# A change to a kernel

A Trainium2 kernel in Tile for eight cores. Each change is traced through the code before it is run; then its result is given, and at the end why.

## The inputs

From the reference program:

~~~python
D_MODEL = 1024
BATCH = 1
SEQ = 512
DEPTH = 2
M_HEADS = 4
M_DH = D_MODEL // M_HEADS
M_W = M_HEADS * M_DH
M_CHUNK = 128
CONV_W = 4
POOL_WINDOWS = (2, 4, 8, 16)
POOL_GROUPS = 4
POOL_W = D_MODEL
POOL_G = POOL_W // POOL_GROUPS
A_HEADS = 8
A_DK = 64
A_DV = 2 * A_DK
A_QK_W = A_HEADS * 2 * A_DK
A_V_W = A_HEADS * A_DV
Q_BLOCK = 128
ROPE_THETA = 10000.0
N_BRANCH = 3
FF = -(-8 * D_MODEL // (3 * 256)) * 256
NORM_EPS = 1e-6
NEG_BIG = -1e30
SPLIT_SIZES = (M_W, M_W, M_W, M_W, M_HEADS, M_HEADS, POOL_W, A_QK_W, A_QK_W, A_V_W, N_BRANCH * D_MODEL)
N_IN = sum(SPLIT_SIZES)
kernel_name = "hybrid_mlstm_pool_diffattn_block"
_drawn_inputs = setup_float32
def setup_float32(seed: int = 0) -> dict:
    key = jax.random.key(0)
    ks = jax.random.split(key, 18)
    f32 = jnp.float32
    def nrm(k, shape, scale):
        return jax.random.normal(k, shape, f32) * scale
    x = nrm(ks[0], (BATCH, SEQ, D_MODEL), 1.0)
    g_mix = 1.0 + nrm(ks[1], (DEPTH, D_MODEL), 0.02)
    w_in = nrm(ks[2], (DEPTH, D_MODEL, N_IN), D_MODEL ** -0.5)
    b_i = nrm(ks[3], (DEPTH, M_HEADS), 0.1)
    b_f = jnp.linspace(3.0, 6.0, M_HEADS, dtype=f32)[None, :] + nrm(ks[4], (DEPTH, M_HEADS), 0.1)
    b_if = jnp.concatenate([b_i, b_f], axis=-1)
    conv_qk = nrm(ks[5], (DEPTH, CONV_W, 2 * M_W), CONV_W ** -0.5)
    w_m_out = nrm(ks[6], (DEPTH, M_W, D_MODEL), M_W ** -0.5)
    w_pool = nrm(ks[7], (DEPTH, POOL_GROUPS, POOL_G, POOL_G), POOL_G ** -0.5)
    pool_scale = 1.0 + nrm(ks[8], (DEPTH, POOL_W), 0.02)
    g_qk = 1.0 + nrm(ks[9], (DEPTH, 2, A_DK), 0.02)
    lam_p = nrm(ks[10], (DEPTH, 4, A_DK), 0.1)
    g_diff_head = 1.0 + nrm(ks[11], (DEPTH, A_DV), 0.02)
    w_diff_out = nrm(ks[12], (DEPTH, A_V_W, D_MODEL), A_V_W ** -0.5)
    w_out = nrm(ks[13], (DEPTH, D_MODEL, D_MODEL), D_MODEL ** -0.5)
    g_ffn = 1.0 + nrm(ks[14], (DEPTH, D_MODEL), 0.02)
    w_gate_up = nrm(ks[15], (DEPTH, D_MODEL, 2 * FF), D_MODEL ** -0.5)
    w_down = nrm(ks[16], (DEPTH, FF, D_MODEL), FF ** -0.5)
    return {"x": x, "g_mix": g_mix, "w_in": w_in, "b_if": b_if, "conv_qk": conv_qk,
            "w_m_out": w_m_out, "w_pool": w_pool, "pool_scale": pool_scale, "g_qk": g_qk,
            "lam_p": lam_p, "g_diff_head": g_diff_head, "w_diff_out": w_diff_out, "w_out": w_out,
            "g_ffn": g_ffn, "w_gate_up": w_gate_up, "w_down": w_down}
def setup_float32(seed=0):
    import zlib
    import numpy as np
    out = dict(_drawn_inputs(seed))
    spreads = {}
    factors = {'pool_scale': 4.774, 'g_qk': 3.693, 'g_diff_head': 5.014, 'g_ffn': 3.064}
    for name, (base, spread) in spreads.items():
        noise = np.random.default_rng([zlib.crc32(name.encode()), seed]).standard_normal(out[name].shape)
        drawn = base * np.exp(spread * noise) if base else spread * noise
        out[name] = __import__('jax').numpy.asarray(drawn.astype(out[name].dtype))
    for name, factor in factors.items():
        out[name] = (out[name] * factor).astype(out[name].dtype)
    return out
def setup_inputs():
    return {k: jnp.asarray(v).astype(jnp.bfloat16) for k, v in setup_float32(0).items()}
~~~

## The kernel

This version passes the check below. Parts that the changes do not touch are left out, as marked.

~~~python
import contextlib
import math
import numpy as np
import ml_dtypes
from concourse import mybir, bass
from concourse.replica_groups import get_hbm_peer
BF = mybir.dt.bfloat16
HF = mybir.dt.float16
F32 = mybir.dt.float32
I32 = mybir.dt.int32
ALU = mybir.AluOpType
ACTF = mybir.ActivationFunctionType
AX = mybir.AxisListType
D = 1024
S = 512
DEPTH = 2
FF = 2816
FC = FF // 8
EPS = 1e-6
NEG = -1e30
O_MQ, O_MK, O_MV, O_MO, O_IF, O_PU, O_AQ, O_AK, O_AV, O_G = (
    0, 1024, 2048, 3072, 4096, 4104, 5128, 6152, 7176, 8200)
FT = (128, 128, 96)
NH = 2
_z = (np.cos(np.pi * (np.arange(64) + 0.5) / 64) + 1) / 2
LG = [float(c) for c in np.polynomial.polynomial.polyfit(_z, np.log1p(_z), 3)]
HS = S // NH
NB = HS // 128
LEAD = (5.0, 5.0)
def input_shard_spec():
    all8 = ("core_a", "core_b", "hbm")
    return {
        "w_m_out": (None, None, all8),
        "w_diff_out": (None, None, all8),
        "w_out": (None, None, all8),
        "w_down": (None, None, all8),
        "w_pool": (None, ("core_a", "core_b"), None, "hbm"),
        "g_ffn": (None, all8),
        "pool_scale": (None, all8),
    }
def _consts():
    p = np.arange(128)
    ident = np.eye(128, dtype=np.float32)
# ... lines 44 to 49 left out
    half = 32
# ... lines 51 to 58 left out
    cs = np.concatenate([cos, sin], 1).astype(np.float16)
# ... lines 60 to 68 left out
class _Tile:
    def __init__(self, rec, pool, shape, dt, tag, bufs, name, psum):
        self.rec, self.pool, self.shape, self.dt, self.tag, self.bufs, self.name, self.psum = rec, pool, list(shape), dt, tag, bufs, name, psum
        self.real, self.hist, self.users = None, [], 0
        self.slot = (id(pool), tag)
        rec.cap[self.slot] = max(bufs, rec.cap.get(self.slot, 0))
    def get(self):
        if self.real is None:
            self.real = self.pool.tile(self.shape, self.dt, tag=self.tag, bufs=self.bufs, name=self.name)
        return self.real
# ... lines 79 to 91 left out
class _Ap:
    def __init__(self, base, chain, reg):
        self.base, self.chain, self.reg = base, chain, reg
    def get(self):
        v = self.base.get()
        for m, a, k in self.chain:
            v = getattr(v, m)(*a, **k)
        return v
    def __getitem__(self, idx):
        return _Ap(self.base, self.chain + (("__getitem__", (idx,), {}),), self.reg)
    def __getattr__(self, m):
        if m.startswith("_"):
            raise AttributeError(m)
        return lambda *a, **k: _Ap(self.base, self.chain + ((m, a, k),), self.reg)
    @property
    def cols(self):
        n = 1
        for lo, hi in self.reg[1:]:
            n *= hi - lo
        return n
    @property
    def bytes(self):
        return self.cols * (self.reg[0][1] - self.reg[0][0]) * (4 if self.base.dt == F32 else 2)
class _Op:
    __slots__ = ("i", "eng", "dur", "lat", "dma", "emit", "preds", "succs", "tiles", "cp", "start", "end", "left", "ready", "lead", "post", "inst")
class _Recorder:
    HOP = {"pe": 0.2, "dve": 0.13, "act": 0.145, "pool": 0.19, "sp": 0.0}
    SAME = {"pe": 0.024, "dve": 0.127, "act": 0.142, "pool": 0.12, "sp": 0.0}
    AHEAD = 1.0
    def __init__(self):
        self.ops, self.cap, self.lead = [], {}, 0.0
# ... lines 123 to 149 left out
    def schedule(self):
# ... lines 151 to 158 left out
        free = {e: 0.0 for e in engs}
# ... lines 160 to 172 left out
        while len(order) < n:
# ... lines 174 to 180 left out
            for e in engs:
# ... lines 182 to 184 left out
                while waiting[e]:
# ... lines 186 to 214 left out
                    for s in o.succs:
# ... lines 216 to 218 left out
                        q.left -= 1
                        if not q.left:
                            heapq.heappush(pend, (q.ready, q.i))
                    break
# ... lines 223 to 236 left out
        self.order = sorted(order, key=lambda o: (o.start, o.i))
        return max(o.end for o in ops)
    def emit(self, tc):
        last = []
        for o in self.order:
            o.inst = o.emit()
            if o.eng == "pe":
                last.append(o)
            elif o.eng == "sp" and o.start > 12.0 and not any(ops.eng != "sp" and o.start < ops.end + 0.3 for ops in (self.ops[p] for p in o.preds)):
                done = [p for p in last[-40:] if p.end <= o.start]
                if done:
                    tc.add_manual_dep(o.inst.ins, done[-1].inst.ins.name,
                                      mybir.DependencyInfo(mybir.DependencyClass.Sync, mybir.DependencyReason.SCHED_ONLY), reason="load in its turn")
class _Pool:
    def __init__(self, rec, pool, psum=False):
        self.rec, self.pool, self.psum, self.n = rec, pool, psum, 0
    def tile(self, shape, dt, tag=None, bufs=1, name=None):
        self.n += 1
        return _Tile(self.rec, self.pool, shape, dt, tag or f"{name}_{self.n}", bufs, name, self.psum)
def _real(v):
    return v.get() if isinstance(v, _Ap) else v
class _Engine:
    def __init__(self, rec, name, eng):
        self.rec, self.name, self.eng = rec, name, eng
    def cost(self, m, out, ins_, kw):
        n = out.cols
        if self.name == "act":
            return 0.055 + n * 0.00083 + (0.045 if m == "activation" else 0.0) + 0.045 * sum(isinstance(kw.get(k), _Ap) for k in ("scale", "bias"))
        if self.name == "pool":
            return 0.35 + 0.16 * n if m == "tensor_tensor" and n < 64 else 0.1 + n * 0.0022
        if self.name == "dve":
            if m == "reduce_max" or m == "reduce_sum":
                n = max(a.cols for a in ins_)
            if m == "tensor_tensor_scan":
                return 0.07 + n * 0.0021
            fast = not out.base.psum and not any(a.base.psum for a in ins_) and not (m.startswith("tensor_") and m in ("tensor_mul", "tensor_add", "tensor_sub", "tensor_tensor")) and m not in ("scalar_tensor_tensor", "reduce_max", "reduce_sum")
            return 0.067 + n * (0.00055 if fast else 0.00104)
        raise ValueError(self.name)
    def __getattr__(self, m):
        def call(*args, **kw):
            vals = list(args) + list(kw.values())
            out = kw["out"] if "out" in kw else args[0]
            outs = [out] + ([kw["accum_out"]] if "accum_out" in kw else [])
            ins_ = [v for v in vals if isinstance(v, _Ap) and not any(v is o for o in outs)]
            if any(v is out for v in (list(args[1:]) + [x for k, x in kw.items() if k != "out"])):
                ins_.append(out)
            dur = self.cost(m, out, ins_, kw) + (0.09 if "accum_out" in kw else 0.0)
            def emit():
                getattr(self.eng, m)(*[_real(a) for a in args], **{k: _real(v) for k, v in kw.items()})
            self.rec.add(self.name, dur, emit, ins_, outs)
        return call
class _Tensor:
    def __init__(self, rec, eng):
        self.rec, self.eng = rec, eng
    def transpose(self, out, in_, ident):
        f32 = in_.base.dt == F32
        self.rec.add("pe", 0.24 if f32 else 0.067, lambda: self.eng.transpose(_real(out), _real(in_), _real(ident)), [in_, ident], [out])
    def group(self, out, pairs, start=True, stop=True, unit=4):
        n = len(pairs)
        for c0 in range(0, n, unit):
            part = list(range(c0, min(n, c0 + unit)))
            f32 = pairs[c0][0].base.dt == F32
            cols = max(out.cols, 32)
            dur = len(part) * max(0.026, cols * 0.000513 * (4 if f32 else 1))
            def emit(part=part):
                for i in part:
                    r = self.eng.matmul(_real(out), lhsT=_real(pairs[i][0]), rhs=_real(pairs[i][1]), start=start and i == 0, stop=stop and i == n - 1)
                return r
            self.rec.add("pe", dur, emit, [a for i in part for a in pairs[i]], [out])
class _Sync:
    def __init__(self, rec, eng):
        self.rec, self.eng = rec, eng
    def dma_start(self, out, in_, slow=False):
        ap = out if isinstance(out, _Ap) else in_
        cost = max(0.02, ap.bytes / (180e3 if slow else 360e3))
        self.rec.add("sp", 0.4, lambda: self.eng.dma_start(out=_real(out), in_=_real(in_)), [in_], [out], lat=0.9, dma=cost, post=0.9)
class _Nc:
    def __init__(self, rec, nc):
        self.vector, self.scalar, self.gpsimd = (_Engine(rec, n, e) for n, e in (("dve", nc.vector), ("act", nc.scalar), ("pool", nc.gpsimd)))
        self.tensor, self.sync = _Tensor(rec, nc.tensor), _Sync(rec, nc.sync)
def kernel(tc, ins, outs):
# ... lines 318 to 330 left out
    with contextlib.ExitStack() as es:
        rec = _Recorder()
        cp, wp, rp, ap, ap2 = (_Pool(rec, es.enter_context(tc.sbuf_pool(name=n, bufs=1))) for n in ("const", "wts", "remote", "act", "act2"))
        pp = _Pool(rec, es.enter_context(tc.psum_pool(name="psum", bufs=1)), psum=True)
        nc = _Nc(rec, core)
        epsc = cp.tile([128, 1], F32, name="epsc")
        nc.vector.memset(epsc[:], math.log(2.0))
        lab = ["st"]
        def psum(tag, shape, dt=F32):
            tag = tag[:-1]
            return pp.tile(shape, dt, tag=tag, bufs={"mm": 5, "x": 3}[tag], name="ps_" + lab[0])
        R = {}
        for h in range(NH):
            for nms in (("o", "f0"), ("hm", "f1"), ("mg", "f2"), ("xa", "xb")):
                t = rp.tile([128, 8, HS], BF, name=f"r_{nms[0]}{h}")
                for nm in nms:
                    R[nm, h] = t
            for l in range(DEPTH):
                R["qk", l, h] = rp.tile([128, 3, HS], BF, name=f"r_qk{l}{h}")
            for nm in ("sa", "sb"):
                R[nm, h] = rp.tile([128, 8, NB], F32, name=f"r_{nm}{h}")
        kb = cp.tile([128, 640], BF, name="kb")
        x_sb = [wp.tile([128, NB, D], BF, tag=("w_wg", "w_wu")[h], name=f"x_sb{h}") for h in range(NH)]
        x_own = ap.tile([128, 4, 128], BF, name="x_own")
        kf = cp.tile([128, 512], F32, name="kf")
        cs16 = cp.tile([128, 2 * S], HF, name="cs16")
        band = cp.tile([128, 272], BF, name="band")
        vr = cp.tile([32, 128], BF, name="vr")
        cvr = cp.tile([8, 2, 128], BF, name="cvr")
        lamp = cp.tile([128, DEPTH, 4, 64], BF, name="lamp")
        bif = cp.tile([128, DEPTH, 8], BF, name="bif")
# ... lines 362 to 373 left out
        def small_loads():
            nc.sync.dma_start(out=lamp[:].rearrange("p l a b -> p (l a b)"),
                                in_=ins["lam_p"].rearrange("l a b -> (l a b)").unsqueeze(0).to_broadcast([128, DEPTH * 256]))
            nc.sync.dma_start(out=bif[:].rearrange("p l a -> p (l a)"),
                                in_=ins["b_if"].rearrange("l a -> (l a)").unsqueeze(0).to_broadcast([128, DEPTH * 8]))
            nc.sync.dma_start(out=vr[8:9, :], in_=ins["g_mix"][1:2, bass.ds(pid * 128, 128)])
            nc.sync.dma_start(out=vr[9:11, :], in_=ins["g_ffn"][:, :])
            nc.sync.dma_start(out=vr[11:13, :], in_=ins["pool_scale"][:, :])
            nc.sync.dma_start(out=vr[13:15, :], in_=ins["g_diff_head"][:, :])
        ident, maskb, perm, bones, onesb = (kb[:, i * 128:(i + 1) * 128] for i in range(5))
        identf, trif, onesf, pmask = (kf[:, i * 128:(i + 1) * 128] for i in range(4))
        cosf, sinf = cs16[:, 0:S], cs16[:, S:2 * S]
        W = [dict() for _ in range(DEPTH)]
        def wload(l, nm, shape, src, rearr=True):
            t = wp.tile(shape, BF, tag="w_" + nm, name=f"w_{nm}")
            nc.sync.dma_start(out=t[:], in_=src, slow=shape[2] <= 128)
            W[l][nm] = t
# ... lines 391 to 411 left out
        def load_layer_rest(l):
            wpt = wp.tile([128, 2, 128], BF, tag="w_wp", name="w_wp")
# ... lines 414 to 422 left out
            for i, n in enumerate(FT):
                t = wp.tile([128, 8, 128], BF, tag=f"w_dn{i}", name=f"w_dn{i}")
# ... lines 425 to 430 left out
        def bcast(dst, src, pat):
            def emit():
                s = cc.sems[sem_i[0]]
                sem_i[0] += 1
                inc = cc.remote_dma_broadcast_einops(dst.get(), src.get(), remote_sem=s, repeat=pat)
                cc.wait_inc(s, inc, acquire=[dst.get()])
            rec.add("pool", 0.1, emit, [src], [dst], lat=0.35, dma=max(0.05, src.bytes * 8 / 360e3), post=1.1)
        def to_peer(dst, src):
            def emit():
                s = cc.sems[sem_i[0]]
                sem_i[0] += 1
                n = 0
                for arm in tc.SwitchCoreId([mybir.EngineType.Pool], n=128):
                    peer = get_hbm_peer(arm.pa)
                    n = bin(peer.peer_dma_mask).count("1")
                    cc.remote_dma(dst.get(), src.get(), remote_sem=s, pid=peer.peer_pid,
                                  routing_id=peer.peer_routing_id, dma_engine_mask=peer.peer_dma_mask)
                cc.wait_inc(s, n, acquire=[dst.get()])
            rec.add("pool", 0.6, emit, [src], [dst], lat=0.35, dma=src.bytes / 430e3, post=1.1)
        def mmg(o, pairs, after=None, start=True, stop=True):
            nc.tensor.group(o, pairs, start, stop)
        vc = cp.tile([128, 64], F32, name="vc")
        tp = psum("x1", [128, 64], BF)
        lst = nc.tensor.transpose(tp[:, 0:8], vr[0:8, :], ident[0:8, 0:8])
        nc.vector.tensor_copy(vc[:, 0:8], tp[:, 0:8])
        tp = psum("x1", [128, 64], BF)
        nc.tensor.transpose(tp[:, 0:32], vr[:], ident[0:32, 0:32])
        nc.vector.tensor_copy(vc[:, 8:24], tp[:, 8:24])
        tp = psum("x1", [128, 64], BF)
        for ti in range(2):
            nc.tensor.transpose(tp[:, ti * 8:ti * 8 + 8], cvr[:, ti, :], ident[0:8, 0:8])
        nc.vector.tensor_copy(vc[:, 24:40], tp[:, 0:16])
        def vcol(i):
            return vc[:, i:i + 1]
        kfull = ap.tile([128, S], HF, name="kfull")
        qz = ap.tile([128, 2, S], HF, name="qz")
        ub = ap.tile([128, 2, S + 4], BF, name="ub")
        tok = ap.tile([128, 4, 258], BF, name="tok")
        Mb = ap.tile([128, S], F32, name="Mb")
        acol = ap.tile([128, 4], F32, name="acol")
        lfp = ap.tile([128, 5], F32, name="lfp")
        nc.gpsimd.memset(qz[:], 0.0)
        nc.gpsimd.memset(ub[:, :, 0:3], 0.0)
        nc.gpsimd.memset(tok[:, :, 256:258], 2.0)
        nc.gpsimd.memset(lfp[:], 0.0)
        T_AV, T_MV, T_PU = 0, 128, 256
        hT0 = [ap.tile([128, 8, HS], HF, name=f"hT0{h}") for h in range(NH)]
        vss0 = [ap.tile([128, NB], F32, name=f"vss0{h}") for h in range(NH)]
        lab[0] = "x0"
        for h in range(NH):
            for kp in range(4):
                tp = psum(f"mm{h}", [128, 2, HS], BF)
                for kk in range(2):
                    for b in range(NB):
                        k = 2 * kp + kk
                        nc.tensor.transpose(tp[:, kk, b * 128:(b + 1) * 128], x_sb[h][:, b, k * 128:(k + 1) * 128], ident)
                for kk in range(2):
                    k = 2 * kp + kk
                    if kk == 0:
                        nc.vector.tensor_scalar_mul(hT0[h][:, k, :], tp[:, kk, :], vcol(k))
                    else:
                        nc.scalar.activation(hT0[h][:, k, :], tp[:, kk, :], ACTF.Copy, scale=vcol(k))
            for b in range(NB):
                nc.scalar.activation(wp.tile([128, D], BF, tag="w_dn0", name="junk")[:], x_sb[h][:, b, :], ACTF.Square, accum_out=vss0[h][:, b:b + 1])
        lprod = ap2.tile([128, 2 * DEPTH, 64], F32, tag="f2k1", bufs=3, name="lprod")
        lv = lamp[:].rearrange("p l (a two) b -> p (l a) two b", two=2)
        lsum = cp.tile([128, 2 * DEPTH], F32, name="lsum")
        lexp = cp.tile([128, 2 * DEPTH], F32, name="lexp")
        nlam = cp.tile([128, DEPTH], F32, name="nlam")
        gdh = cp.tile([128, DEPTH], F32, name="gdh")
        def lam_prep():
            nc.vector.tensor_mul(lprod[:], lv[:, :, 0, :], lv[:, :, 1, :])
            nc.vector.reduce_sum(lsum[:], lprod[:], axis=AX.X)
            nc.scalar.activation(lexp[:], lsum[:], ACTF.Exp)
            for l in range(DEPTH):
                nc.vector.scalar_tensor_tensor(nlam[:, l:l + 1], in0=lexp[:, 2 * l + 1:2 * l + 2], scalar=-lam_init[l],
                                               in1=lexp[:, 2 * l:2 * l + 1], op0=ALU.add, op1=ALU.subtract)
                nc.vector.tensor_scalar_mul(gdh[:, l:l + 1], vcol(13 + l), 1.0 - lam_init[l])
        lam_prep()
        xres = [None] * NH
        def x_own_prep(h):
            lab[0] = "xown"
            tp = psum(f"x{h}", [128, HS], BF)
            for b in range(NB):
                nc.tensor.transpose(tp[:, b * 128:(b + 1) * 128], x_own[:, h * NB + b, :], ident)
            xres[h] = ap.tile([128, HS], F32, tag=f"xres{h}", bufs=2, name="xres")
            nc.vector.tensor_copy(xres[h][:], tp[:])
        L = [dict() for _ in range(DEPTH)]
        def T(h, tag, shape, dt=F32, bufs=1):
            return ap2.tile(shape, dt, tag=f"{tag}{h}", bufs=bufs, name=f"{tag}{h}")
        def layer_prep(l):
            st = L[l]
            cg = ap.tile([128, 2, S], HF, tag="cosg", bufs=2, name="cosg")
            sg = ap.tile([128, 2, S], HF, tag="sing", bufs=2, name="sing")
            eng = nc.vector
            for qk, sc in ((0, 0.125), (1, 1.0)):
                eng.tensor_scalar(cg[:, qk, :], cosf, vcol(16 + 2 * l + qk), sc, ALU.mult, ALU.mult)
                eng.tensor_scalar(sg[:, qk, :], sinf, vcol(20 + 2 * l + qk), sc, ALU.mult, ALU.mult)
            st["cg"], st["sg"] = cg, sg
            dg = ap.tile([128, 2, 4, 128], BF, tag="diag", bufs=1, name="diag")
            for ti in range(2):
                for j in range(4):
                    eng.tensor_scalar(dg[:, ti, j, :], ident, vcol(24 + 8 * ti + 4 * l + j), None, ALU.mult)
            st["dg"] = dg
            wif = ap.tile([128, 8, 2], BF, tag="wif", bufs=2, name="wif")
            if8 = W[l]["if8"]
            bi = ap.tile([128, 2], F32, tag="bi", bufs=2, name="bi")
# ... lines 538 to 541 left out
        def rsqrt(h, tag, v, n):
            y, t = T(h, tag + "y", [128, n]), T(h, tag + "t", [128, n])
            nc.vector.tensor_scalar(y[:].bitcast(I32), v.bitcast(I32), -0.5, float(0x5F1FFFF9), ALU.mult, ALU.add)
            for c0, c1 in ((-2.38924456, -0.703952253), (-3.0, -0.5)):
                nc.vector.tensor_mul(t[:], y[:], y[:])
                nc.vector.tensor_mul(t[:], t[:], v)
                nc.vector.tensor_scalar(t[:], t[:], c0, c1, ALU.add, ALU.mult)
                nc.vector.tensor_mul(y[:], y[:], t[:])
            return y
        def norm_scale(h, nm, ss=None):
            v = T(h, nm + "v", [128, NB])
            if ss is None:
                ssum = T(h, nm + "s", [128, NB])
                nc.vector.reduce_sum(ssum[:], R[nm, h][:].rearrange("p r b -> p b r"), axis=AX.X)
            else:
                ssum = ss
            nc.vector.tensor_scalar(v[:], ssum[:], 1.0 / D, EPS, ALU.mult, ALU.add)
            rc = rsqrt(h, nm, v[:], NB)
            rh = T(h, nm + "h", [128, NB], HF)
            nc.vector.tensor_copy(rh[:], rc[:])
            rbp = psum(f"x{h}", [128, HS])
            lst = None
            for b in range(NB):
                lst = mmg(rbp[:, b * 128:(b + 1) * 128], [(rh[:, b:b + 1].to_broadcast([128, 128]), ident)], after=lst)
            rb = T(h, nm + "b", [128, HS])
            nc.scalar.copy(rb[:], rbp[:])
            return v, rc, rb
        def gate_scalars(l, h, X, rc):
# ... lines 570 to 598 left out
            fp = psum(f"x{h}", [128, NB])
            mmg(fp[:], [(trif, lf[:]), (onesf, lfp[:, h * NB:h * NB + NB])])
            fc = T(h, "fc", [128, NB])
            nc.vector.tensor_copy(fc[:], fp[:])
# ... lines 603 to 606 left out
            for b in range(NB):
                lst = mmg(ab[:, b * 128:(b + 1) * 128], [(ac[:, b:b + 1].to_broadcast([128, 128]), identf)], after=lst)
            abs_ = T(h, "abs", [128, HS])
            nc.scalar.copy(abs_[:], ab[:])
            init = NEG if h == 0 else Mb[:, h * HS - 1:h * HS]
            nc.vector.tensor_tensor_scan(Mb[:, h * HS:(h + 1) * HS], abs_[:], abs_[:], init, ALU.max, ALU.max)
            mc = psum(f"x{h}", [128, NB])
            lst = None
            for b in range(NB):
                lst = mmg(mc[:, b:b + 1], [(Mb[:, h * HS + b * 128:h * HS + (b + 1) * 128], identf[:, 0:1])], after=lst)
            em = T(h, "em", [128, NB])
            nc.vector.tensor_add(em[:], fc[:], mc[:])
            nc.scalar.activation(em[:], em[:], ACTF.Exp, scale=-1.0, bias=epsc[:])
            pts = []
            for j in range((h + 1) * NB):
# ... lines 622 to 624 left out
                if j >= h * NB:
                    nc.vector.scalar_tensor_tensor(pt[:, 0:128], in0=Mb[:, t0:t0 + 128], scalar=acol[:, j:j + 1],
                                                   in1=pmask, op0=ALU.subtract, op1=ALU.add)
                    if n > 128:
                        nc.vector.tensor_scalar(pt[:, 128:n], Mb[:, t0 + 128:t0 + n], acol[:, j:j + 1], None, ALU.subtract)
                    nc.scalar.activation(pt[:, 0:n], pt[:, 0:n], ACTF.Exp, scale=-1.0)
                else:
                    nc.scalar.activation(pt[:, 0:n], Mb[:, t0:t0 + n], ACTF.Exp, scale=-1.0, bias=acol[:, j:j + 1])
                pts.append(pt)
            st["em", h], st["pt", h] = em, pts
        def attn_qk(l, h, X, v):
            lab[0] = f"aqk{l}{h}"
            st, w = L[l], W[l]
            cs = slice(h * HS, (h + 1) * HS)
            ps = psum(f"mm{h}", [128, 2, HS])
            lst = mmg(ps[:, 0, :], [(w["aq"][:, k, :], X[:, k, :]) for k in range(8)])
            mmg(ps[:, 1, :], [(w["ak"][:, k, :], X[:, k, :]) for k in range(8)], after=lst)
            qb = T(h, "qb", [128, 2, HS], HF)
            sq = T(h, "sq", [128, 2, HS], BF)
            nc.scalar.activation(sq[:], ps[:], ACTF.Square)
            nc.scalar.copy(qb[:], ps[:])
            t1 = T(h, "f2k", [128, 2, HS], F32, 3)
            nc.vector.tensor_mul(t1[:], ps[:], st["cg"][:, :, cs])
            sp = psum(f"x{h}", [128, 2, NB, 2])
            lst = None
            for qk in range(2):
                for b in range(NB):
                    lst = mmg(sp[:, qk, b, :], [(sq[:, qk, b * 128:(b + 1) * 128], bones[:, 0:65:64])], after=lst)
            rp_ = psum(f"mm{h}", [128, 2, HS])
            mmg(rp_[:], [(perm, qb[:])])
            rsq = T(h, "rsq", [128, 2, NB, 2])
            for qk in (1, 0):
                nc.vector.scalar_tensor_tensor(rsq[:, qk], in0=v[:].unsqueeze(2).to_broadcast([128, NB, 2]),
                                               scalar=EPS, in1=sp[:, qk], op0=ALU.mult, op1=ALU.add)
            ry = rsqrt(h, "rq", rsq[:].rearrange("p a b c -> p (a b c)"), 4 * NB)
            rsq = ry[:].rearrange("p (a b c) -> p a b c", a=2, b=NB)
            st["rq", h] = rsq
            rhi = T(h, "rhi", [128, NB, 2, 64], BF)
            rlo = T(h, "rlo", [128, NB, 2, 64], BF)
            rbc = rsq[:, 1].unsqueeze(3).to_broadcast([128, NB, 2, 64])
            nc.vector.tensor_copy(rhi[:], rbc)
            nc.vector.tensor_sub(rlo[:], rbc, rhi[:])
            kr = psum(f"x{h}", [128, HS])
            lst = None
            for b in range(NB):
                lst = mmg(kr[:, b * 128:(b + 1) * 128],
                          [(r[:, b].rearrange("p c e -> p (c e)"), ident) for r in (rhi, rlo)], after=lst)
            t2 = T(h, "f2k", [128, 2, HS], F32, 3)
            nc.vector.tensor_mul(t2[:], rp_[:], st["sg"][:, :, cs])
            for c in range(2):
                prt = slice(c * 64, (c + 1) * 64)
                nc.vector.tensor_add(qz[prt, c, cs], t1[prt, 0, :], t2[prt, 0, :])
            nc.vector.tensor_add(t1[:, 1, :], t1[:, 1, :], t2[:, 1, :])
            nc.vector.tensor_mul(kfull[:, cs], t1[:, 1, :], kr[:])
        def mqk_conv(l, h, X, rb):
            lab[0] = f"mqk{l}{h}"
            st, w = L[l], W[l]
            ps = psum(f"mm{h}", [128, 2, HS])
            for qk, nm in ((0, "mq"), (1, "mk")):
                mmg(ps[:, qk, :], [(w[nm][:, k, :], X[:, k, :]) for k in range(8)])
            nc.vector.tensor_mul(ub[:, :, 3 + h * HS:3 + (h + 1) * HS], ps[:], rb[:].unsqueeze(1).to_broadcast([128, 2, HS]))
            pc = psum(f"mm{h}", [128, 2, HS])
            for qk in range(2):
                mmg(pc[:, qk, :], [(st["dg"][:, qk, j, :], ub[:, qk, h * HS + j:h * HS + j + HS]) for j in range(4)])
            th = T(h, "f2k", [128, 2, HS], F32, 3)
            nc.scalar.activation(th[:], pc[:], ACTF.Tanh, scale=0.5)
            mine = T(h, f"mqk{l}", [128, 3, HS], BF)
            nc.vector.scalar_tensor_tensor(mine[:, 0:2, :], in0=th[:], scalar=1.0, in1=pc[:], op0=ALU.add, op1=ALU.mult)
            st["qk", h] = (mine, R["qk", l, h])
        def token_major(l, h, X, rc):
            lab[0] = f"tok{l}{h}"
            w = W[l]
            mine = L[l]["qk", h][0]
            for b in range(NB):
                gb = h * NB + b
                ps = psum(f"mm{h}", [128, 384])
                lst = None
                for o0, nm, n in ((T_AV, "av", 128), (T_PU, "pu", 128), (T_MV, "mv", 128)):
                    lst = mmg(ps[:, o0:o0 + n], [(X[:, k, b * 128:(b + 1) * 128], w[nm][:, k, :]) for k in range(8)], after=lst)
                nc.scalar.activation(tok[:, gb, 0:256], ps[:, 0:256], ACTF.Copy, scale=rc[:, b:b + 1])
                nc.scalar.activation(mine[:, 2, b * 128:(b + 1) * 128], ps[:, 256:384], ACTF.Copy, scale=rc[:, b:b + 1])
            to_peer(R["qk", l, h][:], mine[:])
        def gates(l, h, X, rb, nms):
            lab[0] = f"gat{l}{h}"
            st, w = L[l], W[l]
            ps = psum(f"mm{h}", [128, 2, HS])
            lst = None
            for i, nm in enumerate(nms):
                lst = mmg(ps[:, i, :], [(w[nm][:, k, :], X[:, k, :]) for k in range(8)], after=lst)
            t = T(h, "tg_" + nms[0], [128, 2, HS])
            nc.vector.tensor_mul(t[:], ps[:], rb[:].unsqueeze(1).to_broadcast([128, 2, HS]))
            nc.scalar.activation(t[:], t[:], ACTF.Tanh, scale=0.5)
            for i, nm in enumerate(nms):
                st["tm", nm, h] = t[:, i, :]
        def mlstm(l, h):
            lab[0] = f"mls{l}{h}"
            st = L[l]
            pts, em = st["pt", h], st["em", h]
            sws = []
            for j in range((h + 1) * NB):
                t0 = max(j * 128, h * HS)
                n = (h + 1) * HS - t0
                sp = psum(f"x{h}", [128, HS])
                ks, qs = st["qk", j // NB], st["qk", h]
                mmg(sp[:, 0:n], [(ks[i][:, 1, (j % NB) * 128:(j % NB + 1) * 128], qs[i][:, 0, t0 - h * HS:t0 - h * HS + n]) for i in range(2)])
                sw = T(h, f"sw{j}", [128, HS], BF)
                nc.vector.scalar_tensor_tensor(sw[:, 0:n], in0=sp[:, 0:n], scalar=1.0 / 64.0, in1=pts[j][:, 0:n], op0=ALU.mult, op1=ALU.mult)
                sws.append((sw, t0))
            hb = T(h, "hb", [128, NB, 128], BF)
            for b in range(NB):
                gb = h * NB + b
                pv = psum(f"x{h}", [128, 130])
                mmg(pv[:], [(sws[j][0][:, gb * 128 - sws[j][1]:gb * 128 - sws[j][1] + 128], tok[:, j, T_MV:T_MV + 130]) for j in range(gb + 1)])
                rec = T(h, f"rec{b}", [128, 1])
                nc.vector.tensor_scalar_mul(rec[:], pv[:, 128:129], -1.0)
                nc.vector.scalar_tensor_tensor(rec[:], in0=pv[:, 128:129], scalar=em[:, b:b + 1], in1=rec[:], op0=ALU.max, op1=ALU.max)
                nc.vector.reciprocal(rec[:], rec[:])
                nc.scalar.activation(hb[:, b, :], pv[:, 0:128], ACTF.Copy, scale=rec[:])
            tp = psum(f"x{h}", [128, HS], BF)
            for b in range(NB):
                nc.tensor.transpose(tp[:, b * 128:(b + 1) * 128], hb[:, b, :], ident)
            hg = T(h, "hg", [128, HS], BF)
            nc.vector.scalar_tensor_tensor(hg[:], in0=st["tm", "mo", h], scalar=1.0, in1=tp[:], op0=ALU.add, op1=ALU.mult)
            bcast(R["hm", h][:], hg[:], "R p f -> S p R f")
        def diff(l, h):
            lab[0] = f"dif{l}{h}"
            st = L[l]
            ob = T(h, "ob", [128, NB, 128], BF)
            e0 = T(h, "e0", [128, NB])
            pvl = []
            for b in range(NB):
                gb = h * NB + b
                n = (gb + 1) * 128
                pc, rr = [], []
                for c in range(2):
                    sp = psum(f"x{h}", [128, 512])
                    lst = mmg(sp[:, 0:n], [(qz[:, c, gb * 128:n], kfull[:, 0:n])], stop=False)
                    mmg(sp[:, gb * 128:n], [(ident, maskb)], after=lst, start=False)
                    nm = T(h, f"nm{c}{b}", [128, 1])
                    rq = st["rq", h][:, 0, b, c:c + 1]
                    nc.vector.reduce_max(nm[:], sp[:, 0:n], axis=AX.X, negate=True)
                    nc.vector.tensor_mul(nm[:], nm[:], rq)
                    p = T(h, f"p{c}", [128, (h + 1) * HS], BF)
                    r = T(h, f"r{c}{b}", [128, 1])
                    nc.scalar.activation(p[:, 0:n], sp[:, 0:n], ACTF.Exp, bias=nm[:], scale=rq, accum_out=r[:])
                    pc.append(p)
                    rr.append(r)
                ra = T(h, f"ra{b}", [128, 1])
                nc.vector.reciprocal(ra[:], rr[1][:])
                nc.vector.scalar_tensor_tensor(ra[:], in0=rr[0][:], scalar=nlam[:, l:l + 1], in1=ra[:], op0=ALU.mult, op1=ALU.mult)
                a = T(h, "a", [128, (h + 1) * HS], BF)
                nc.vector.scalar_tensor_tensor(a[:, 0:n], in0=pc[1][:, 0:n], scalar=ra[:], in1=pc[0][:, 0:n], op0=ALU.mult, op1=ALU.add)
                tp = psum(f"x{h}", [128, 512], BF)
                for j in range(gb + 1):
                    nc.tensor.transpose(tp[:, j * 128:(j + 1) * 128], a[:, j * 128:(j + 1) * 128], ident)
                at = T(h, "at", [128, (h + 1) * HS], BF)
                nc.scalar.copy(at[:, 0:n], tp[:, 0:n])
                pv = psum(f"x{h}", [128, 128])
                mmg(pv[:], [(at[:, j * 128:(j + 1) * 128], tok[:, j, T_AV:T_AV + 128]) for j in range(gb + 1)])
                pvs = T(h, f"pvs{b}", [128, 128])
                nc.scalar.copy(pvs[:], pv[:])
                so = T(h, f"so{b}", [128, 1])
                jk = T(h, "jk", [128, 128], BF)
                nc.scalar.activation(jk[:], pvs[:], ACTF.Square, accum_out=so[:])
                pvl.append(pvs)
                eb = e0[:, b:b + 1]
                nc.vector.scalar_tensor_tensor(eb, in0=rr[0][:], scalar=128.0 * EPS, in1=rr[0][:], op0=ALU.mult, op1=ALU.mult)
                nc.vector.tensor_scalar(eb, eb, so[:], 1.0 / 128.0, ALU.add, ALU.mult)
            ey = rsqrt(h, "e0", e0[:], NB)
            for b in range(NB):
                nc.vector.tensor_scalar_mul(ob[:, b, :], pvl[b][:], ey[:, b:b + 1])
            tp = psum(f"x{h}", [128, HS], BF)
            for b in range(NB):
                nc.tensor.transpose(tp[:, b * 128:(b + 1) * 128], ob[:, b, :], ident)
            og = T(h, "og", [128, HS], BF)
            nc.vector.tensor_scalar_mul(og[:], tp[:], gdh[:, l:l + 1])
            bcast(R["o", h][:], og[:], "R p f -> S p R f")
        def poolmix(l, h):
            lab[0] = f"pool{l}{h}"
            st, w = L[l], W[l]
            pl = psum(f"mm{h}", [128, 2, HS])
            lst = None
            for c in range(2):
                for b in range(NB):
                    gb = h * NB + b
                    dgm = band[:, 0:128] if gb == 0 else band[:, 128:256]
                    def u(g):
                        return st["qk", g // NB][c][:, 2, (g % NB) * 128:(g % NB + 1) * 128]
                    lst = mmg(pl[:, c, b * 128:(b + 1) * 128], [(u(gb), dgm)], after=lst, stop=gb == 0)
                    if gb > 0:
                        lst = mmg(pl[:, c, b * 128:b * 128 + 16], [(u(gb - 1), band[:, 256:272])], after=lst, start=False)
            pd = T(h, "sq", [128, 2, HS], BF)
            nc.scalar.copy(pd[:], pl[:])
            yp = psum(f"mm{h}", [128, HS])
            mmg(yp[:], [(w["wp"][:, c, :], pd[:, c, :]) for c in range(2)])
            ys = T(h, "pt0", [128, HS])
            nc.scalar.activation(ys[:], yp[:], ACTF.Copy, scale=vcol(11 + l))
            m2 = T(h, "m2", [128, HS])
            nc.vector.scalar_tensor_tensor(m2[:], in0=st["tm", "g1", h], scalar=1.0, in1=ys[:], op0=ALU.add, op1=ALU.mult)
            st["m2", h] = m2
        def merge(l, h):
            lab[0] = f"mrg{l}{h}"
            st, w = L[l], W[l]
            acc = st["m2", h]
            for nm, wn, g in (("o", "wd", "g2"), ("hm", "wm", "g0")):
                yp = psum(f"mm{h}", [128, HS])
                mmg(yp[:], [(w[wn][:, k, :], R[nm, h][:, k, :]) for k in range(8)])
                m = T(h, "pt1" if nm == "o" else "pt0", [128, HS])
                nc.vector.scalar_tensor_tensor(m[:], in0=st["tm", g, h], scalar=1.0, in1=yp[:], op0=ALU.add, op1=ALU.mult)
                acc2 = T(h, "mga" if nm == "hm" else "abs", [128, HS], BF if nm == "hm" else F32)
                nc.vector.tensor_add(acc2[:], acc[:], m[:])
                acc = acc2
            bcast(R["mg", h][:], acc[:], "R p f -> S p R f")
        def resid(h, ps, gcol, rx, rsq):
            xn = ap.tile([128, HS], F32, tag=f"xres{h}", bufs=2, name="xres")
            nc.vector.scalar_tensor_tensor(xn[:], in0=ps[:], scalar=0.5, in1=xres[h][:], op0=ALU.mult, op1=ALU.add)
            xres[h] = xn
            xg = T(h, "xg", [128, HS], BF)
            nc.vector.tensor_scalar_mul(xg[:], xn[:], gcol)
            bcast(R[rx, h][:], xg[:], "R p f -> S p R f")
            sq = T(h, "xsq", [128, HS], BF)
            nc.scalar.activation(sq[:], xn[:], ACTF.Square)
            sp = psum(f"x{h}", [128, NB])
            lst = None
            for b in range(NB):
                lst = mmg(sp[:, b:b + 1], [(sq[:, b * 128:(b + 1) * 128], onesb[:, 0:1])], after=lst)
            row = T(h, "ss" + rx, [128, NB])
            nc.vector.tensor_copy(row[:], sp[:])
            bcast(R[rsq, h][:], row[:], "R p f -> S p R f")
        def outproj(l, h):
            lab[0] = f"out{l}{h}"
            ps = psum(f"mm{h}", [128, HS])
            mmg(ps[:], [(W[l]["wo"][:, k, :], R["mg", h][:, k, :]) for k in range(8)])
            resid(h, ps, vcol(9 + l), "xa", "sa")
        def ffn(l, h):
            lab[0] = f"ffn{l}{h}"
            w = W[l]
            X = R["xa", h]
            _, _, rb = norm_scale(h, "sa")
            for i, n in enumerate(FT):
                ps = psum(f"mm{h}", [128, 2, HS])
                lst = mmg(ps[0:n, 0, :], [(w["wg"][:, k, i * 128:i * 128 + n], X[:, k, :]) for k in range(8)])
                mmg(ps[0:n, 1, :], [(w["wu"][:, k, i * 128:i * 128 + n], X[:, k, :]) for k in range(8)], after=lst)
                gu = T(h, "f2k", [128, 2, HS], F32, 3)
                nc.vector.tensor_mul(gu[0:n], ps[0:n], rb[0:n].unsqueeze(1).to_broadcast([n, 2, HS]))
                th = T(h, "pt1", [128, HS])
                nc.scalar.activation(th[0:n], gu[0:n, 0, :], ACTF.Tanh, scale=0.5)
                nc.vector.scalar_tensor_tensor(th[0:n], in0=th[0:n], scalar=1.0, in1=gu[0:n, 0, :], op0=ALU.add, op1=ALU.mult)
                f = T(h, f"ff{i}", [128, HS], BF)
                nc.vector.tensor_mul(f[0:n], th[0:n], gu[0:n, 1, :])
                bcast(R[f"f{i}", h][0:n], f[0:n], "R p f -> S p R f")
        def down(l, h):
            lab[0] = f"dwn{l}{h}"
            w = W[l]
            if l < DEPTH - 1:
                ps = psum(f"mm{h}", [128, HS])
                mmg(ps[:], [(w[f"dn{i}"][0:n, r, :], R[f"f{i}", h][0:n, r, :]) for i, n in enumerate(FT) for r in range(8)])
                resid(h, ps, vcol(8), "xb", "sb")
                return
            tp = psum(f"x{h}", [128, NB, 128])
            for b in range(NB):
                nc.tensor.transpose(tp[:, b, :], xres[h][:, b * 128:(b + 1) * 128], identf)
            xt = T(h, "pt0", [128, NB, 128])
            nc.scalar.copy(xt[:], tp[:])
            ps = psum(f"mm{h}", [128, NB, 128])
            lst = None
            for b in range(NB):
                lst = mmg(ps[:, b, :], [(R[f"f{i}", h][0:n, r, b * 128:(b + 1) * 128], w[f"dn{i}"][0:n, r, :])
                                        for i, n in enumerate(FT) for r in range(8)], after=lst)
            ot = T(h, "ot", [128, NB, 128], BF)
            nc.vector.scalar_tensor_tensor(ot[:], in0=ps[:], scalar=0.5, in1=xt[:], op0=ALU.mult, op1=ALU.add)
            dst = R["xb", h][:].rearrange("p r (b c) -> p (r b c)", b=NB).rearrange("p (b r c) -> p b r c", b=NB, r=8)
            bcast(dst, ot[:], "R p b c -> S p b R c")
# ... lines 898 to 900 left out
        for l in range(DEPTH):
            if l > 0:
                load_layer_in(l)
                load_layer_rest(l)
            layer_prep(l)
            for h in range(NH):
                X = hT0[h] if l == 0 else R["xb", h]
                lab[0] = f"nrm{l}{h}"
                rec.lead = LEAD[l] * (1 - h)
                v, rc, rb = norm_scale(h, "sb", vss0[h] if l == 0 else None)
                attn_qk(l, h, X, v)
                gate_scalars(l, h, X, rc)
                mqk_conv(l, h, X, rb)
                token_major(l, h, X, rc)
                diff(l, h)
                gates(l, h, X, rb, ("mo", "g0"))
                mlstm(l, h)
                gates(l, h, X, rb, ("g1", "g2"))
                poolmix(l, h)
                if l == 0:
                    x_own_prep(h)
                merge(l, h)
                outproj(l, h)
                ffn(l, h)
                down(l, h)
        for t in R.values():
            t.get()
# ... lines 928 to 933 left out
~~~

## The check

Each version is built for the chip and then run in the instruction-level simulator with its race detector on. The run must end, and the outputs must be finite and agree with the reference within bounds. A version can fail by a data race, a semaphore race, a deadlock, NaN or inf, wrong values, a read of memory that it has not written, or a refusal by the build. The simulator fills memory that was never written with NaN and refuses most reads of bytes that still belong to an earlier tile. Tile gives a tile its slot at its first write; tiles of one tag take their slots in the order in which the code first writes them, while other ready work may be reordered; a deadlock over slots is found when the kernel is built.

## Change 1, to the kernel above

~~~diff
--- before.py
+++ after.py
@@ -263,14 +263,21 @@
         if self.name == "act":
             return 0.055 + n * 0.00083 + (0.045 if m == "activation" else 0.0) + 0.045 * sum(isinstance(kw.get(k), _Ap) for k in ("scale", "bias"))
         if self.name == "pool":
-            return 0.35 + 0.16 * n if m == "tensor_tensor" and n < 64 else 0.1 + n * 0.0022
+            return 0.12 + n * 0.002
         if self.name == "dve":
             if m == "reduce_max" or m == "reduce_sum":
                 n = max(a.cols for a in ins_)
             if m == "tensor_tensor_scan":
                 return 0.07 + n * 0.0021
-            fast = not out.base.psum and not any(a.base.psum for a in ins_) and not (m.startswith("tensor_") and m in ("tensor_mul", "tensor_add", "tensor_sub", "tensor_tensor")) and m not in ("scalar_tensor_tensor", "reduce_max", "reduce_sum")
-            return 0.067 + n * (0.00055 if fast else 0.00104)
+            wide = out.base.psum or any(a.base.psum for a in ins_)
+            half = not wide and out.base.dt != F32 and not any(a.base.dt == F32 and a.cols > 1 for a in ins_)
+            if m in ("scalar_tensor_tensor", "reduce_max", "reduce_sum") or wide:
+                rate = 0.00104
+            elif m in ("tensor_mul", "tensor_add", "tensor_sub", "tensor_tensor"):
+                rate = 0.00052 if half else 0.00104
+            else:
+                rate = 0.00036 if half else 0.00065
+            return 0.067 + n * rate
         raise ValueError(self.name)
     def __getattr__(self, m):
         def call(*args, **kw):
@@ -492,7 +499,7 @@
                         nc.scalar.activation(hT0[h][:, k, :], tp[:, kk, :], ACTF.Copy, scale=vcol(k))
             for b in range(NB):
                 nc.scalar.activation(wp.tile([128, D], BF, tag="w_dn0", name="junk")[:], x_sb[h][:, b, :], ACTF.Square, accum_out=vss0[h][:, b:b + 1])
-        lprod = ap2.tile([128, 2 * DEPTH, 64], F32, tag="f2k1", bufs=3, name="lprod")
+        lprod = ap2.tile([128, 2 * DEPTH, 64], F32, name="lprod")
         lv = lamp[:].rearrange("p l (a two) b -> p (l a) two b", two=2)
         lsum = cp.tile([128, 2 * DEPTH], F32, name="lsum")
         lexp = cp.tile([128, 2 * DEPTH], F32, name="lexp")
@@ -643,8 +650,8 @@
             sq = T(h, "sq", [128, 2, HS], BF)
             nc.scalar.activation(sq[:], ps[:], ACTF.Square)
             nc.scalar.copy(qb[:], ps[:])
-            t1 = T(h, "f2k", [128, 2, HS], F32, 3)
-            nc.vector.tensor_mul(t1[:], ps[:], st["cg"][:, :, cs])
+            t1 = T(h, "rt1", [128, 2, HS], HF)
+            nc.vector.tensor_mul(t1[:], qb[:], st["cg"][:, :, cs])
             sp = psum(f"x{h}", [128, 2, NB, 2])
             lst = None
             for qk in range(2):
@@ -659,34 +666,34 @@
             ry = rsqrt(h, "rq", rsq[:].rearrange("p a b c -> p (a b c)"), 4 * NB)
             rsq = ry[:].rearrange("p (a b c) -> p a b c", a=2, b=NB)
             st["rq", h] = rsq
-            rhi = T(h, "rhi", [128, NB, 2, 64], BF)
-            rlo = T(h, "rlo", [128, NB, 2, 64], BF)
-            rbc = rsq[:, 1].unsqueeze(3).to_broadcast([128, NB, 2, 64])
-            nc.vector.tensor_copy(rhi[:], rbc)
-            nc.vector.tensor_sub(rlo[:], rbc, rhi[:])
             kr = psum(f"x{h}", [128, HS])
-            lst = None
-            for b in range(NB):
-                lst = mmg(kr[:, b * 128:(b + 1) * 128],
-                          [(r[:, b].rearrange("p c e -> p (c e)"), ident) for r in (rhi, rlo)], after=lst)
-            t2 = T(h, "f2k", [128, 2, HS], F32, 3)
-            nc.vector.tensor_mul(t2[:], rp_[:], st["sg"][:, :, cs])
+            for b in range(NB):
+                mmg(kr[:, b * 128:(b + 1) * 128], [(rsq[:, 1, b, :].unsqueeze(2).to_broadcast([128, 2, 64]), identf)])
+            rs = T(h, "rs", [128, 2, HS], HF)
+            nc.scalar.copy(rs[:], rp_[:])
+            t2 = T(h, "rt2", [128, 2, HS], HF)
+            nc.vector.tensor_mul(t2[:], rs[:], st["sg"][:, :, cs])
             for c in range(2):
                 prt = slice(c * 64, (c + 1) * 64)
                 nc.vector.tensor_add(qz[prt, c, cs], t1[prt, 0, :], t2[prt, 0, :])
             nc.vector.tensor_add(t1[:, 1, :], t1[:, 1, :], t2[:, 1, :])
             nc.vector.tensor_mul(kfull[:, cs], t1[:, 1, :], kr[:])
-        def mqk_conv(l, h, X, rb):
+        def normed(l, h, X, rb):
+            xn = T(h, "xn", [128, 8, HS], HF)
+            for k in range(0, 8, 2):
+                nc.gpsimd.tensor_tensor(xn[:, k:k + 2, :], X[:, k:k + 2, :], rb[:].unsqueeze(1).to_broadcast([128, 2, HS]), ALU.mult)
+            return xn
+        def mqk_conv(l, h, X):
             lab[0] = f"mqk{l}{h}"
             st, w = L[l], W[l]
             ps = psum(f"mm{h}", [128, 2, HS])
             for qk, nm in ((0, "mq"), (1, "mk")):
                 mmg(ps[:, qk, :], [(w[nm][:, k, :], X[:, k, :]) for k in range(8)])
-            nc.vector.tensor_mul(ub[:, :, 3 + h * HS:3 + (h + 1) * HS], ps[:], rb[:].unsqueeze(1).to_broadcast([128, 2, HS]))
+            nc.scalar.copy(ub[:, :, 3 + h * HS:3 + (h + 1) * HS], ps[:])
             pc = psum(f"mm{h}", [128, 2, HS])
             for qk in range(2):
                 mmg(pc[:, qk, :], [(st["dg"][:, qk, j, :], ub[:, qk, h * HS + j:h * HS + j + HS]) for j in range(4)])
-            th = T(h, "f2k", [128, 2, HS], F32, 3)
+            th = T(h, "f2k", [128, 2, HS], HF)
             nc.scalar.activation(th[:], pc[:], ACTF.Tanh, scale=0.5)
             mine = T(h, f"mqk{l}", [128, 3, HS], BF)
             nc.vector.scalar_tensor_tensor(mine[:, 0:2, :], in0=th[:], scalar=1.0, in1=pc[:], op0=ALU.add, op1=ALU.mult)
@@ -704,16 +711,15 @@
                 nc.scalar.activation(tok[:, gb, 0:256], ps[:, 0:256], ACTF.Copy, scale=rc[:, b:b + 1])
                 nc.scalar.activation(mine[:, 2, b * 128:(b + 1) * 128], ps[:, 256:384], ACTF.Copy, scale=rc[:, b:b + 1])
             to_peer(R["qk", l, h][:], mine[:])
-        def gates(l, h, X, rb, nms):
+        def gates(l, h, X, nms):
             lab[0] = f"gat{l}{h}"
             st, w = L[l], W[l]
             ps = psum(f"mm{h}", [128, 2, HS])
             lst = None
             for i, nm in enumerate(nms):
                 lst = mmg(ps[:, i, :], [(w[nm][:, k, :], X[:, k, :]) for k in range(8)], after=lst)
-            t = T(h, "tg_" + nms[0], [128, 2, HS])
-            nc.vector.tensor_mul(t[:], ps[:], rb[:].unsqueeze(1).to_broadcast([128, 2, HS]))
-            nc.scalar.activation(t[:], t[:], ACTF.Tanh, scale=0.5)
+            t = T(h, "tg_" + nms[0], [128, 2, HS], HF)
+            nc.scalar.activation(t[:], ps[:], ACTF.Tanh, scale=0.5)
             for i, nm in enumerate(nms):
                 st["tm", nm, h] = t[:, i, :]
         def mlstm(l, h):
@@ -819,7 +825,7 @@
             mmg(yp[:], [(w["wp"][:, c, :], pd[:, c, :]) for c in range(2)])
             ys = T(h, "pt0", [128, HS])
             nc.scalar.activation(ys[:], yp[:], ACTF.Copy, scale=vcol(11 + l))
-            m2 = T(h, "m2", [128, HS])
+            m2 = T(h, "m2", [128, HS], HF)
             nc.vector.scalar_tensor_tensor(m2[:], in0=st["tm", "g1", h], scalar=1.0, in1=ys[:], op0=ALU.add, op1=ALU.mult)
             st["m2", h] = m2
         def merge(l, h):
@@ -829,9 +835,9 @@
             for nm, wn, g in (("o", "wd", "g2"), ("hm", "wm", "g0")):
                 yp = psum(f"mm{h}", [128, HS])
                 mmg(yp[:], [(w[wn][:, k, :], R[nm, h][:, k, :]) for k in range(8)])
-                m = T(h, "pt1" if nm == "o" else "pt0", [128, HS])
+                m = T(h, "m" + nm, [128, HS], HF)
                 nc.vector.scalar_tensor_tensor(m[:], in0=st["tm", g, h], scalar=1.0, in1=yp[:], op0=ALU.add, op1=ALU.mult)
-                acc2 = T(h, "mga" if nm == "hm" else "abs", [128, HS], BF if nm == "hm" else F32)
+                acc2 = T(h, "mga" if nm == "hm" else "mgb", [128, HS], BF if nm == "hm" else HF)
                 nc.vector.tensor_add(acc2[:], acc[:], m[:])
                 acc = acc2
             bcast(R["mg", h][:], acc[:], "R p f -> S p R f")
@@ -865,9 +871,9 @@
                 ps = psum(f"mm{h}", [128, 2, HS])
                 lst = mmg(ps[0:n, 0, :], [(w["wg"][:, k, i * 128:i * 128 + n], X[:, k, :]) for k in range(8)])
                 mmg(ps[0:n, 1, :], [(w["wu"][:, k, i * 128:i * 128 + n], X[:, k, :]) for k in range(8)], after=lst)
-                gu = T(h, "f2k", [128, 2, HS], F32, 3)
+                gu = T(h, "gu", [128, 2, HS], HF, 2)
                 nc.vector.tensor_mul(gu[0:n], ps[0:n], rb[0:n].unsqueeze(1).to_broadcast([n, 2, HS]))
-                th = T(h, "pt1", [128, HS])
+                th = T(h, "fth", [128, HS], HF, 2)
                 nc.scalar.activation(th[0:n], gu[0:n, 0, :], ACTF.Tanh, scale=0.5)
                 nc.vector.scalar_tensor_tensor(th[0:n], in0=th[0:n], scalar=1.0, in1=gu[0:n, 0, :], op0=ALU.add, op1=ALU.mult)
                 f = T(h, f"ff{i}", [128, HS], BF)
@@ -910,12 +916,13 @@
                 v, rc, rb = norm_scale(h, "sb", vss0[h] if l == 0 else None)
                 attn_qk(l, h, X, v)
                 gate_scalars(l, h, X, rc)
-                mqk_conv(l, h, X, rb)
+                XN = normed(l, h, X, rb)
+                mqk_conv(l, h, XN)
                 token_major(l, h, X, rc)
                 diff(l, h)
-                gates(l, h, X, rb, ("mo", "g0"))
+                gates(l, h, XN, ("mo", "g0"))
                 mlstm(l, h)
-                gates(l, h, X, rb, ("g1", "g2"))
+                gates(l, h, XN, ("g1", "g2"))
                 poolmix(l, h)
                 if l == 0:
                     x_own_prep(h)
~~~

### Trace

**1. Hunks in order.**
- `cost`: new rates for pool and dve; estimates only.
- `lprod`: leaves tag `f2k1` (bufs 3) for its own tag in `ap2`.
- `attn_qk`: `t1`, `t2` become fp16 tiles `rt1`, `rt2`. `t1` reads `qb` instead of PSUM `ps`, and a new `rs` holds `rp_`. `rhi`/`rlo` go, and `kr` comes from a float32 matmul of a broadcast `rsq` against `identf`.
- `normed`: new tile `xn` [128,8,256] fp16, filled by four GpSimd `tensor_tensor` ops.
- `mqk_conv`, `gates`: take `XN`, drop the `rb` multiply; `th` and `t` become fp16, and `f2k` has one buffer.
- `poolmix`, `merge`: `m2`, `m`, `acc2` become fp16 under tags `m2`, `mo`, `mhm`, `mgb`.
- `ffn`: `gu` (2 buffers) and `th` as `fth` (2 buffers), fp16.
- Call sites: `XN = normed(...)` after `gate_scalars`.

**2. Cost model.** `half` reads `out.base.dt`, `a.base.dt` and `a.cols`, all of which an `_Ap` has. `ins_` is filtered to `_Ap`, and for a `memset` it is empty, so `any` gives False. Every branch sets `rate`. The numbers reach only `rec.add`; the body of `schedule` is partly left out, but the printed part releases a successor only when `q.left` reaches 0. A changed duration therefore changes the order among ready work, not an edge.

**3. Tags.** `T` appends h, giving `rt10`, `rt20`, `rs0`, `xn0`, `gu0`, `fth0`, `mo0`, `mhm0`, `mgb0`. Printed neighbours are `rsq0`, `sw..`, `r000`, `m20`, `mga0`; none is equal. `gate_scalars` is partly left out, so its unseen tags cannot be compared. `lprod` gets `lprod_<n>` from `tag or f"{name}_{self.n}"`. Before, it shared `f2k1`, which now has one 1 KiB buffer; with the new tag nothing still depends on bufs 3.

**4. Space.** Per half: `f2k` 6144 to 1024 is −5120; `rt1`, `rt2`, `rs` +3072; `rhi`, `rlo` −1024; two `tg_` tiles −2048; `m2` −512; `mo`, `mhm`, `mgb` +1536; `gu` +2048; `fth` +1024; `xn` +4096. That is +3072. Both halves and `lprod` make about +7 KiB per partition. The total cannot be formed, since loads and `gate_scalars` are partly left out. The printed large tiles (weights near 46 KiB, remote near 39, act near 33, constants under 10, `ap2` above 70) stay under the roughly 208 KiB usable per partition given by the Trainium skill (SBUF).

**5. Rotary part.** Is `qb` written before `t1` reads it? `nc.scalar.copy(qb[:], ps[:])` precedes it and the recorder sees `qb` as its input. `rs` is written by `nc.scalar.copy(rs[:], rp_[:])` before `t2`. In `nc.vector.tensor_add(qz[prt, c, cs], t1[prt, 0, :], t2[prt, 0, :])` both inputs start at partition 0 for c=0 and 64 for c=1, so the quadrants agree. `t1[:, 1, :]` is updated in place over identical bytes and then multiplied by one PSUM operand, `kr`. Range: `qb` was already fp16, and the multiplier is `g_qk` near 3.7, with 0.125 for q, far from 65504.

Precision: `qz` and `kfull` were already fp16. Two more roundings near 2^-11 act on logits whose spread is about 14, giving errors of some thousandths to a hundredth. That stays small.

**6. `kr`.** `ry` has 4·NB = 8 columns, viewed as [128,2,2,2]. `rsq[:, 1, b, :]` is [128,2], and the broadcast makes [128,2,64]: 128 stationary columns. Output row m = c·64+e, column n receives `rsq[n,1,b,c]`, the same matrix the two bf16 parts built. Both operands are float32; `group` reads `base.dt` and finds F32. Partitions lie in dim 0, as the Trainium skill (SBUF) demands, with free steps (1,2) and (0,64). A stationary operand with two free dims is new: the passing code uses the zero-step `rh[:, b:b+1].to_broadcast([128, 128])` with one. The Trainium skill puts an operand in a 4-D pattern, so the form is encodable; whether the builder's shape test flattens it is not printed. A small doubt remains.

In PSUM, b=0 fills columns 0–127 and b=1 128–255, each with `start` on its only matmul. The second start clears bits, not data, and nothing accumulates afterwards on b=0.

**7. `normed`.** k = 0, 2, 4, 6; each op covers [128,2,256], and the four together fill all eight chunks before `XN[:, k, :]` is read. `rb` is SBUF, from `nc.scalar.copy(rb[:], rbp[:])`, so GpSimd touches no PSUM. X is `hT0` (fp16) in layer 0 and `R["xb", h]` (bf16) in layer 1; `rb` is float32, the output fp16. Mixed operand dtypes go through the ordinary fp32 elementwise path. `rb[p, n]` is the scale of token n on every partition, so scaling X before the matmul equals the old scaling of its output. Normalised values are a few units; fp16 holds them.

The Trainium skill (GPSIMD) warns that cores are not ordered between Pool instructions. Here each core reads and writes its own partitions, the four outputs are disjoint, and the consumer is TensorE behind Tile's semaphore.

**8. Pool queue.** Could `normed` stand behind a `cc.wait_inc` that needs it? `bcast` emits the send before its wait, and all eight cores run one recorded order. An order by dependencies puts nothing ahead whose inputs need the later op, so no cycle appears on the printed lines.

**9. Remote reuse.** `xa` and `xb` share one tile, so a peer's layer-1 `xg` must not land while X is still read. A peer sends it after `outproj`, which needs this core's `mg`. `mg` needs `m2` (through `g1`), `g2`, `g0`, `o` and `hm`. Every gate needs XN, hence all four Pool reads; `attn_qk` and `token_major` feed `o` and `hm`. The new reader is behind the same chain. XN itself is local; layer 1's first write waits for layer 0's gate matmuls.

**10. Convolution and gates.** `ub[:, :, 3 + h * HS:...]` gets the already scaled `ps`; columns 0–2 keep their zeros. `th` with one buffer is consumed by the next vector op, and h=0 and h=1 have separate tags. `gates` reads `ps` once through Tanh with scale 0.5, releasing its bank sooner than before. PSUM requests per tag are unchanged: `ps`, `rp_` on `mm`, `sp`, `kr` on `x`.

**11. Merge and ffn.** m lives across one add; `mgb` is read for the second add, and the last `acc2` is still BF, matching `R["mg", h]`. With `FT` = 128, 128, 96, the slices `[0:n]` match in `gu`, `th` and `f`, so rows 96–127 are not read. `gu` is near ±15 and fp16 is finer than the bf16 of `f`. The third trip waits for the first `gu`, last read by `f0`, which does not depend on the third.

**12. Weighing.** No printed line leads to a failure. The riskiest new access is the Pool read of X in the shared remote tile; `mmg(ps[:, i, :], [(w[nm][:, k, :], X[:, k, :]) ...])` in `gates`, fed with XN, puts it before `mg` is sent. Behind it come the two-dim stationary `rsq` operand and the unseen `gate_scalars` tags. The forecast is that the version passes.

Verdict before the run: it passes the check (chance of passing: 80 in 100).

### Result

The version was refused by the build.

~~~text
AssertionError: matmul: the stationary operand (lhsT) lowers to [[8, 128], [1, 2], [0, 64]], which must be a [K, M] pattern with exactly one free dimension (got 3 dims including the partition dim); slice or rearrange lhsT so its free dims merge (the compiler back end: "RHS AP can only have one free dimension")
~~~

## Trying a fix

Step 6 of the trace named this fault as its remaining doubt: `rsq[:, 1, b, :]` broadcast to [128, 2, 64] is the message's [[8, 128], [1, 2], [0, 64]], and steps 1 and 0 cannot merge. The repair must supply 128 contiguous stationary columns, here from a float32 tile `rk`.

~~~diff
--- before.py
+++ after.py
@@ -667,7 +667,9 @@
             rsq = ry[:].rearrange("p (a b c) -> p a b c", a=2, b=NB)
             st["rq", h] = rsq
+            rk = T(h, "rk", [128, NB, 2, 64])
+            nc.vector.tensor_copy(rk[:], rsq[:, 1].unsqueeze(3).to_broadcast([128, NB, 2, 64]))
             kr = psum(f"x{h}", [128, HS])
             for b in range(NB):
-                mmg(kr[:, b * 128:(b + 1) * 128], [(rsq[:, 1, b, :].unsqueeze(2).to_broadcast([128, 2, 64]), identf)])
+                mmg(kr[:, b * 128:(b + 1) * 128], [(rk[:, b].rearrange("p c e -> p (c e)"), identf)])
             rs = T(h, "rs", [128, 2, HS], HF)
             nc.scalar.copy(rs[:], rp_[:])
~~~

`rk[:, b]` is 128 adjacent float32 values, so the stationary operand has one free dimension; the removed `rhi` was sliced the same way, and the copy's source view is the old `rbc`. Both matmul operands stay float32. `rk` adds 1 KiB per half, 2 KiB in all, and one vector copy. The refusal stopped the build early, so a fault in `normed`, the fp16 tiles or the space could still show; none is visible. Chance of passing: 84 in 100.

The patched version passed the check.

The run confirms that a written-out `rk` gives the builder a form that it accepts, and that no second fault stops the check; the patched version was not run on a chip. The patch cures the fault. It gives up the direct broadcast, for one vector copy and 1 KiB per half, and keeps the single float32 matmul per `b`. The try asked for more than the rule does: the columns need not be contiguous, since the message asks only for one free dimension, and the passing `rh[:, b:b+1].to_broadcast([128, 128])` has a single zero step. No other printed stationary operand needs mending. No hunk was tested alone.

## Why change 1 failed

The deciding rule comes from the build's message: a matmul's stationary operand is a [K, M] pattern whose free dims merge into one. Before the change, `rhi` and `rlo` were real tiles, so `r[:, b].rearrange("p c e -> p (c e)")` joined adjacent columns. The new view has a step-1 dim of 2 and a step-0 repeat of 64, which cannot merge into one.

On a chip. The build refuses this version, so no program exists and nothing reaches a chip.

The trace in hindsight. Step 6 reached the right line and let it through. It wrote "free steps (1,2) and (0,64)" correctly, then took the general operand layout, "a 4-D pattern, so the form is encodable", as permission for a matmul's stationary side, and left the rest as "a small doubt".

The printed code held a strong hint. Every stationary operand printed in the passing version has one free dim: slices, broadcasts with a single zero step, and the removed view that flattened a written-out tile first. The change removed exactly that flattening.

Step 12 carried the error on. Its "No printed line leads to a failure" is false, since the `kr` line does, and it ranked the Pool read of X, which the patched version keeps and which passed, above this operand.

Step 2 also erred, without deciding the case. `emit` in `_Recorder` uses the scheduled `start` and `end` times to choose which loads get a `tc.add_manual_dep`, and from which matmul or transpose, so a changed duration can change an edge as well as the order.

Step 4's sum of the changes adds up: +3072 bytes per half and 1024 for `lprod` make 7168. It counts no release of tag `pt1`, which no printed line uses after the change, so it holds only if the left-out lines of `gate_scalars` still use that tag. Its estimate of the tiles in place was not formed from printed lines alone and decided nothing.

To carry over. When a change feeds a new view to a matmul as lhsT, broadcast or not, write out its [step, count] pairs and check that the free dims merge into one; a step-1 dim followed by a step-0 repeat, both with counts above 1, does not.
